# A change to a kernel

A Trainium2 kernel in raw Bass. Each change is traced through the code before it is run; then its result is given, and at the end why.

## The inputs

From the reference program:

~~~python
D_MODEL = 1024
BATCH = 1
SEQ = 1024
DEPTH = 1
DEC_BATCH = 8
DEC_SEQ = 8
PAST_LEN = 4096
PAGE_SIZE = 128
HEAD_DIM = 64
W_A = D_MODEL // 2
W_B = D_MODEL // 4
W_C = D_MODEL // 4
W_MIX = W_A + W_B + W_C
H_A = W_A // HEAD_DIM
KV_A = 2
REP_A = H_A // KV_A
Q_COLS = H_A * HEAD_DIM
KV_COLS = KV_A * HEAD_DIM
L_CMP = 32
SEL_BLOCK = 64
TOP_K = 16
N_LOCAL_FORCED = 2
FORCE_SCORE = 1.0e4
WINDOW = 512
WIN_QBLK = 128
SEL_QBLK = 64
CONV_B = 31
GN_GROUPS = 4
CONV_C = 4
LRU_BLOCKS = 4
LRU_BW = W_C // LRU_BLOCKS
LRU_C = 8.0
NUM_BUCKETS = 32
MAX_DISTANCE = 128
SM_SCALE = HEAD_DIM ** -0.5
EPS = 1e-6
NEG = -1e30
_SIZES = (Q_COLS, KV_COLS, KV_COLS, KV_COLS, KV_COLS, KV_COLS, KV_COLS, 3 * H_A, W_A, 2 * W_B, W_B, W_C, W_C)
D_IN = Q_COLS + 6 * KV_COLS + 3 * H_A + W_A + 3 * W_B + 2 * W_C
kernel_name = 'hymba_nsa_conformer_rglru_step'
~~~

The reference program's inputs, by name, type and shape:

~~~text
x_prompt: float32 [1, 1024, 1024]
x_sample: float32 [8, 8, 1024]
cache_cmp_k: float32 [1, 320, 128, 2, 64]
cache_cmp_v: float32 [1, 320, 128, 2, 64]
cache_sel_k: float32 [1, 320, 128, 2, 64]
cache_sel_v: float32 [1, 320, 128, 2, 64]
cache_win_k: float32 [1, 8, 512, 2, 64]
cache_win_v: float32 [1, 8, 512, 2, 64]
state_conv_b: float32 [1, 8, 30, 256]
state_conv_c: float32 [1, 8, 3, 256]
state_rglru: float32 [1, 8, 256]
page_table: int32 [8, 32]
rel_bias: float32 [32, 8]
g_pre: float32 [1, 1024]
g_post: float32 [1, 1024]
w_in: float32 [1, 1024, 3096]
w_out: float32 [1, 1024, 1024]
w_cmp_k: float32 [1, 32, 64]
w_cmp_v: float32 [1, 32, 64]
conv_b_w: float32 [1, 31, 256]
conv_b_b: float32 [1, 256]
gn_gain: float32 [1, 256]
gn_bias: float32 [1, 256]
w_pw_b: float32 [1, 256, 256]
conv_c_w: float32 [1, 4, 256]
conv_c_b: float32 [1, 256]
w_lru_a: float32 [1, 4, 64, 64]
b_lru_a: float32 [1, 256]
w_lru_x: float32 [1, 4, 64, 64]
b_lru_x: float32 [1, 256]
lru_lambda: float32 [1, 256]
~~~

## The kernel

This version passes the check below. Parts that the changes do not touch are left out, as marked.

~~~python
from contextlib import ExitStack
import numpy as np
import concourse.bass as bass
from concourse import mybir
F32 = mybir.dt.float32
I32 = mybir.dt.int32
ALU = mybir.AluOpType
ACT = mybir.ActivationFunctionType
X = mybir.AxisListType.X
P = 128
D = 1024
T = 1024
NB = 8
DS = 8
S = NB * DS
TOK = T + S
NT = T // P
KD = D // P
HD = 64
G = 2
R = 4
H = G * R
# ... lines 23 to 25 left out
WIN = 512
L_CMP = 32
# ... lines 28 to 31 left out
BUCKETS = 32
MAX_DIST = 128
CB_W = 31
CC_W = 4
EPS = 1e-6
NEG = -1e30
FORCE = 1e4
Q = S
CHUNKS = [(0, 384), (384, 352), (736, 352)]
def columns(widths):
    at, out = 0, {}
# ... lines 43 to 46 left out
GLU_V, GLU_G, XC, ZB, ZC, QT, KC, VC, KS, VS, KW, VW, ZA = 0, 2, 4, 6, 8, 10, 14, 15, 16, 17, 18, 19, 20
# ... lines 48 to 53 left out
NEAR = 4
BIAS_COLS = dict(cmp=NCB, near=L_CMP * NEAR, new=DS, win=WIN)
# ... lines 56 to 62 stand in the diff
    nf = np.maximum(n, 1).astype(np.float32)
    large = half + (np.log(nf / np.float32(half)) / np.float32(np.log(MAX_DIST / half)) * (BUCKETS - half)).astype(np.int32)
    return np.where(n < half, n, np.minimum(large, BUCKETS - 1))
def one_hot_tables():
    p = np.arange(P)
    dist, masked = [], []
# ... lines 69 to 71 left out
    for t in range(DS):
# ... lines 73 to 79 left out
        d = (WIN + t - (WIN // P * p[None, :] + np.arange(WIN // P)[:, None])).ravel()
        dist.append(d), masked.append((d < 0) | (d >= WIN))
# ... lines 82 to 92 stand in the diff
    def put(name, v):
        a, n = CST_AT[name]
# ... lines 95 to 105 left out
    b2, g, t, r = row // Q, row // 32 % G, row // R % DS, row % R
# ... lines 107 to 113 left out
def program(nc, dram, outs, scratch):
    with ExitStack() as ctx:
        def sb(name, shape, dt=F32):
            return ctx.enter_context(nc.sbuf_tensor(name, shape, dt))
        def sem(name):
            return ctx.enter_context(nc.semaphore(name))
        sizes = dict(stage=2 * 2048, wcmp=2048, ring=2 * D, xT=KD * TOK, proj=NPROJ * TOK)
        at, total = {}, 0
# ... lines 122 to 124 left out
        MAIN = sb("main", [P, total])
        def main(name, n=None, off=0):
            a = at[name] + off
            return MAIN[:, a:a + (sizes[name] - off if n is None else n)]
        FREE = at["proj"] + 6 * TOK
        stage = main("stage").rearrange("p (h n) -> p h n", h=2)
        wcmp = main("wcmp")
        ring = main("ring").rearrange("p (s n) -> p s n", s=2)
        xT = main("xT").rearrange("p (k t) -> p k t", k=KD)
# ... lines 134 to 142 stand in the diff
            a, n = CST_AT[name]
            return cst[:, a:a + n]
# ... lines 145 to 147 left out
        ident = c_("ident")
        pages = sb("pages", [P, NB], I32)
# ... lines 150 to 155 stand in the diff
        dec_bias = sb("dec_bias", [P, NBIAS])
        kcn = sb("kcn", [P, NB, P])
        vcn = sb("vcn", [P, NB, P])
        half = sb("half", [P, 2, P])
        ext_b = sb("ext_b", [P, 2, NB, CB_W - 1 + DS])
        ext_c = sb("ext_c", [P, 2, NB, CC_W - 1 + DS])
        h0 = sb("h0", [P, 2, NB])
# ... lines 163 to 166 left out
        w_gate = late[:, 1088:1088 + KD * 3 * H].rearrange("p (k c) -> p k c", k=KD)
        ssq = sb("ssq", [P, 9])
        rstd = sb("rstd", [P, 9])
        spl = sb("spl", [P, 2 * 8])
        cwb = sb("cwb", [P, 2 * 256 + 4 * P])
# ... lines 172 to 175 left out
        def bank(b, n=1):
            return PS[:, 512 * b:512 * (b + n)]
        ld_cst, ld_par, ld_oh, ld_rel, ld_st, ld_pg, ld_wc, ld_wbc, ld_wcmp, ld_wcmp_v = [
# ... lines 179 to 186 stand in the diff
        proj_ps = [sem(f"proj_ps{s}") for s in range(2)]
        proj_sb = [sem(f"proj_sb{s}") for s in range(2)]
        mail = [sem("mail0"), sem("mail1")]
        taken = [sem("taken0"), sem("taken1")]
        glu_sig, u_done, uc_done, conv_done, sq_ready, norm_done = [
            sem(n) for n in ("glu_sig", "u_done", "uc_done", "conv_done", "sq_ready", "norm_done")]
        bz_silu, gates_done, h_done, c_done, scan_in, silu_n = [
            sem(n) for n in ("bz_silu", "gates_done", "h_done", "c_done", "scan_in", "silu_n")]
        a_done, th_done, th_sqrt, mean_sq, rms = [sem(n) for n in ("a_done", "th_done", "th_sqrt", "mean_sq", "rms")]
        var_rt = sem("var_rt")
        st_sb, so_out, out_done = sem("st_sb"), sem("so_out"), sem("out_done")
        scan_done = sem("scan_done")
        gate_done, gates_sb = sem("gate_done"), sem("gates_sb")
        SEM = {}
        def mail_bank(m):
            return bank(6 + m % 2)
        def post(pe, m, last):
            last.then_inc(mail[m % 2], 1)
        def bank_free(eng, m):
            if m >= 2:
# ... lines 207 to 253 stand in the diff
                    pool.wait_ge(k_compressed, 1)
                    pool.dma_start(wcmp, dram["w_cmp_v"].to_broadcast([P, L_CMP * HD])).then_inc(ld_wcmp_v, 16)
                for h in range(2):
                    if n >= 1:
                        pool.wait_ge(stage_free[h], n)
# ... lines 259 to 275 stand in the diff
                act.activation(rstd[0:rows, n:n + 1], rstd[0:rows, n:n + 1], ACT.Sqrt).then_inc(rms, 1)
            for n in range(9):
                rows = P if n < NT else S
                act.wait_ge(ld_x[n], 16)
                act.drain()
# ... lines 281 to 309 stand in the diff
            act.drain()
            if step == 0:
                for c in range(2):
                    act.activation(proj[:, GLU_G + c, :], proj[:, GLU_G + c, :], ACT.Sigmoid).then_inc(glu_sig, 1)
            if step == 1:
                for c in range(2):
                    act.activation(proj[:, ZB + c, :], proj[:, ZB + c, :], ACT.Silu)
            if step == 2:
# ... lines 318 to 335 stand in the diff
            act.wait_ge(ld_par, 16)
            act.activation(spl[:, 0:2], p_("lam", 0, 2), ACT.Abs)
            act.drain()
            act.activation(spl[:, 2:4], spl[:, 0:2], ACT.Exp, scale=-1.0).then_inc(a_done, 1)
        def act_softplus_log(act):
            act.wait_ge(th_done, 1)
            act.activation(spl[:, 6:8], spl[:, 4:6], ACT.Ln).then_inc(a_done, 1)
# ... lines 343 to 351 left out
        def act_decay(act, step):
            for c in range(2):
                if step == 0:
                    act.wait_ge(scan_in, c + 1)
                    act.activation(i_gate[c], r_gate(c), ACT.Tanh, scale=spl[:, 10 + c:11 + c]).then_inc(a_done, 1)
                    act.drain()
                    act.activation(r_gate(c), r_gate(c), ACT.Exp, scale=spl[:, 12 + c:13 + c]).then_inc(a_done, 1)
                else:
                    act.wait_ge(th_done, c + 2)
                    act.activation(i_gate[c], i_gate[c], ACT.Sqrt).then_inc(th_sqrt, 1)
# ... lines 362 to 373 left out
        def act_last_states(act):
            posted(act, M_H)
            act.activation(so[0:1 + NB, 4, :], mail_bank(M_H)[0:1 + NB, 0:256], ACT.Copy).then_inc(taken[M_H % 2], 1)
            act.wait_ge(taken[M_H % 2], M_H // 2 + 1)
            act.drain().then_inc(st_sb, 1)
        def act_branch_gates(act):
            for j, (t0, n) in enumerate(CHUNKS):
                posted(act, M_G + j)
                act.activation(gates_t[0:3 * H, t0:t0 + n], mail_bank(M_G + j)[0:3 * H, 0:n], ACT.Sigmoid).then_inc(taken[(M_G + j) % 2], 1)
                act.wait_ge(taken[(M_G + j) % 2], (M_G + j) // 2 + 1)
                act.drain().then_inc(gates_sb, 1)
        def act_turn_gates(act):
            posted(act, M_GT)
            act.activation(gate_n[:, :, :], mail_bank(M_GT)[:, 0:NT * 3 * H].rearrange("p (n c) -> p n c", n=NT), ACT.Copy)
            act.activation(gate_t[:, :], mail_bank(M_GT)[0:S, NT * 3 * H:(NT + 1) * 3 * H], ACT.Copy)
            act.drain()
            act.drain().then_inc(taken[M_GT % 2], 1)
            act.drain().then_inc(gate_done, 1)
        conv = [proj[:, GLU_G + c, :] for c in range(2)]
        uu = [proj[:, GLU_V + c, :] for c in range(2)]
# ... lines 394 to 417 stand in the diff
                dve.wait_ge(sq_done, n + 1)
                dve.tensor_scalar(rstd[0:rows, n:n + 1], ssq[0:rows, n:n + 1], 1.0 / D, EPS, ALU.mult, ALU.add).then_inc(mean_sq, 1)
            def scale(n):
                rows = P if n < NT else S
# ... lines 422 to 424 left out
                dve.tensor_scalar(xn[0:rows, n, :], xn[0:rows, n, :], rstd[0:rows, n:n + 1], None, ALU.mult).then_inc(x_scaled, 1)
            def evac(n):
                w = P if n < NT else S
# ... lines 428 to 434 stand in the diff
                if n < 9:
# ... lines 436 to 438 left out
                if n >= 2:
# ... lines 440 to 462 stand in the diff
            dve.drain()
            for c in range(2):
                dve.tensor_copy(ext_b[:, c, :, CB_W - 1:], uu[c][:, T:].rearrange("p (b t) -> p b t", b=NB))
            dve.drain()
# ... lines 467 to 473 stand in the diff
        def taps(dve, dst, src, ext, width, w, b):
# ... lines 475 to 486 left out
        def dve_conv_c(dve):
            for c in range(2):
                taps(dve, uc[c], proj[:, XC + c, :], ext_c[:, c], CC_W, lambda k: p_("conv_c_w", c * CC_W + k), p_("conv_c_b", c))
            dve.drain()
            dve.drain().then_inc(uc_done, 1)
# ... lines 492 to 516 left out
        def dve_decay(dve):
            dve.wait_ge(gates_done, 1)
            for c in range(2):
                dve.tensor_tensor(uc[c], uc[c], i_gate[c], ALU.mult).then_inc(scan_in, 1)
# ... lines 521 to 526 stand in the diff
                dve.scalar_tensor_tensor(th, sq, 1.0, th, ALU.add, ALU.mult)
                dve.drain().then_inc(th_done, 1)
        def dve_scan(dve):
            for c in range(2):
                a, th, iu = r_gate(c), i_gate[c], uc[c]
# ... lines 532 to 536 left out
                dve.tensor_tensor(starts(iu), starts(iu), h0[:, c, :], ALU.add)
# ... lines 538 to 547 stand in the diff
                m = M_MEAN + k
                posted(dve, m)
                y = conv[c][:, t0:t0 + n]
                dve.tensor_tensor(y, y, mail_bank(m)[:, 0:n], ALU.subtract).then_inc(taken[m % 2], 1)
                dve.wait_ge(taken[m % 2], m // 2 + 1)
# ... lines 553 to 567 left out
        def dve_pointwise(dve):
            dve.wait_ge(bz_silu, 1)
            for k, (c, t0, n) in enumerate(CC):
                m = M_PW + k
# ... lines 572 to 638 stand in the diff
            for k, (c, t0, n) in enumerate(CC + CC):
                m = M_GATE + k
                bank_free(pe, m)
                post(pe, m, pe.matmul(mail_bank(m)[:, 0:n], (w_a if k < 6 else w_x)[:, c, :], uc[c][:, t0:t0 + n], start=True, stop=True))
# ... lines 643 to 662 left out
        def pe_last_states(pe):
            pe.wait_ge(h_done, 2)
            m = M_H
            bank_free(pe, m)
            for c in range(2):
                last = pe.transpose(mail_bank(m)[0:1 + NB, c * P:(c + 1) * P], i_gate[c][:, T - 1::DS], ident)
            post(pe, m, last)
# ... lines 670 to 683 left out
        def carve(a, n):
            return MAIN[:, a:a + n]
# ... lines 686 to 697 left out
        gap, lsum, wgt = carve(a1 + 7232, 32), carve(a1 + 7264, 16), carve(a1 + 7280, 32)
        vct = carve(a1 + 7312, P)
        ocmp = carve(a1 + 7440, R * P)
        assert a1 + 7952 <= FREE
        sc = carve(0, 2048)
        kd = carve(0, 2 * PAST).rearrange("p (b n) -> p b n", b=2)
        vd = carve(X0, 2 * PAST).rearrange("p (b n) -> p b n", b=2)
        selectors = main("wcmp", 4 * 3 * P)
        NEW = PAST
# ... lines 707 to 745 left out
        for n in names:
            assert n not in SEM
            SEM[n] = sem(n)
        kd_ld, vd_ld, kw_ld, vw_ld, dp_sb, dv = [[sem(f"{n}{b}") for b in range(2)] for n in
                                                               "kd_ld vd_ld kw_ld vw_ld dp_sb dv".split()]
        nat_sb = [sem("nat_sb0"), sem("nat_sb1")]
# ... lines 752 to 758 stand in the diff
                w = P if n < NT else S
# ... lines 760 to 863 left out
        def act_prompt_exp(act):
            act.wait_ge(SEM["cmp_max"], 1)
            act.activation(sc, sc, ACT.Exp).then_inc(SEM["cmp_exp"], 1)
# ... lines 867 to 897 left out
        def dve_decode_queries(dve):
# ... lines 899 to 901 left out
            for g in range(G):
                rows = slice(g * HD, (g + 1) * HD)
# ... lines 904 to 907 left out
        def dve_new_values(dve):
            wait_projections(dve, 10)
# ... lines 910 to 918 stand in the diff
            bank_free(pe, M_TG)
# ... lines 920 to 954 left out
        def act_decode_exp(act):
            act.wait_ge(SEM["dc_sub"], 1)
            act.activation(scd, scd, ACT.Exp).then_inc(SEM["dc_exp"], 1)
# ... lines 958 to 1259 left out
            def turn(k):
                for g in range(G):
                    pe.wait_ge(SEM["p_sb"], 2 * k + g + 1)
                    if k >= 1:
                        pe.wait_ge(SEM["t_sb"], 2 * (k - 1) + g + 1)
                    for e in range(width(k) // P):
                        last = pe.transpose(bank(4 + g)[:, e * P:(e + 1) * P], prob[:, k % 2, g, e * P:(e + 1) * P], ident)
                    last.then_inc(SEM["t_ps"], 1)
# ... lines 1268 to 1313 left out
        NC = PAST // 512
# ... lines 1315 to 1585 left out
        N_NAT = 16 + 2 * NB
# ... lines 1587 to 1595 stand in the diff
            sp.wait_ge(out_done, 16 * 3)
            sp.wait_ge(so_out, 16 * N_SO)
# ... lines 1598 to 1605 left out
        @block.scalar
# ... lines 1607 to 1644 stand in the diff
            act_prompt_turn(act)
            act_branch_a_gates(act, 2, 4)
            act_pairs(act)
            act_decode(act)
# ... lines 1649 to 1678 stand in the diff
            dve_pairs_prepare(dve)
# ... lines 1680 to 1682 left out
            dve_output(dve)
# ... lines 1684 to 1708 stand in the diff
            pe_prompt_turn(pe)
# ... lines 1710 to 1730 left out
    w_tiles = np.stack([k_major(w_in[:, c]).reshape(P, KD * P) for c in tiles])
    rows = np.concatenate([pair(0, r) for r in range(R)] + [np.arange(512, 1024)])
# ... lines 1733 to 1746 left out
               wk=np.tile(i["w_cmp_k"][0].T, (2, 1)), wv=np.tile(i["w_cmp_v"][0].T, (2, 1)))
# ... lines 1748 to 1754 left out
        "w_tiles": w_tiles,
# ... lines 1756 to 1771 left out
_OUTS = [(1, T, D), (NB, DS, D)] + [_KV_P, _KV_S] * 4 + [_WIN_P, _WIN_S] * 2 \
# ... lines 1773 to 1777 left out
    arrays, dram = {}, {}
# ... lines 1779 to 1781 left out
        dram[name] = nc.dram_tensor(f"in_{name}_dram", a.shape, mybir.dt.from_np(a.dtype), kind="ExternalInput").ap()
    outs = [nc.dram_tensor(f"out_{n}_dram", shape, F32, kind="ExternalOutput").ap() for n, shape in enumerate(_OUTS)]
    strip = nc.dram_tensor("bias_strip", (H, P, SKEW), F32, kind="Internal").ap()
# ... lines 1785 to 1788 left out
~~~

## The check

Each version is built for the chip and then run in the instruction-level simulator with its race detector on. The run must end, and the outputs must be finite and agree with the reference within bounds. A version can fail by a data race, a semaphore race, a deadlock, NaN or inf, wrong values, a read of memory that it has not written, or a refusal by the build. The simulator fills memory that was never written with NaN and refuses most reads of bytes that still belong to an earlier tile.

## Change 1, to the kernel above

~~~diff
--- before.py
+++ after.py
@@ -56,7 +56,11 @@
 OH_DEC = 8 * P
 SKEW = 3 * P
 BIAS_AT, NBIAS = columns(BIAS_COLS)
-NOH = OH_DEC + DS * NBIAS + SKEW
+OH_STRIP = OH_DEC
+OH_MASK = OH_STRIP + SKEW
+OH_TOK = OH_MASK + NBIAS
+OH_BIAS = OH_TOK + P
+NOH = OH_BIAS + 2 * NBIAS
 def bucket(dist):
     n = np.maximum(np.asarray(dist), 0)
     half = BUCKETS // 2
@@ -82,11 +86,20 @@
     strip = 2 * P - 1 - np.arange(SKEW)
     dist.append(strip), masked.append(strip < 0)
     dist, masked = np.concatenate(dist), np.concatenate(masked)
-    oh = np.zeros((BUCKETS + 1, dist.size), np.float32)
+    oh = np.zeros((BUCKETS, dist.size), np.float32)
     oh[bucket(dist), np.arange(dist.size)] = 1.0
-    oh[:BUCKETS, masked] = 0.0
-    oh[BUCKETS, masked] = 1.0
-    return oh
+    oh[:, masked] = 0.0
+    o = np.zeros((P, NOH), np.float32)
+    dec = slice(OH_DEC, OH_DEC + DS * NBIAS)
+    for at, cols in ((0, slice(0, OH_DEC)), (OH_STRIP, slice(OH_DEC + DS * NBIAS, None))):
+        n = masked[cols].size
+        o[:BUCKETS, at:at + n] = oh[:, cols]
+        o[BUCKETS, at:at + n] = masked[cols]
+    o[:DS, OH_MASK:OH_MASK + NBIAS] = masked[dec].reshape(DS, NBIAS)
+    o[:DS, OH_TOK:OH_TOK + P] = np.where(np.arange(P)[None, :] % 32 // R == np.arange(DS)[:, None], NEG, 0.0)
+    tok = oh[:, dec].reshape(BUCKETS, 2, 4, NBIAS).transpose(2, 0, 1, 3)
+    o[:, OH_BIAS:] = tok.reshape(P, 2 * NBIAS)
+    return o
 def constant_pack():
     c = np.zeros((P, NCST), np.float32)
     p = np.arange(P)[:, None]
@@ -134,9 +147,9 @@
         proj_flat = main("proj")
         proj = proj_flat.rearrange("p (c t) -> p c t", c=NPROJ)
         xn = main("proj", 9 * D).rearrange("p (n d) -> p n d", n=9)
-        oh = main("proj", NOH, 9 * D)[0:BUCKETS + 1, :]
+        oh = main("proj", NOH, 9 * D)
         states = main("proj", 4 * 256, 9 * D + NOH)
-        tok_tab = main("proj", DS * P, 10 * D + NOH)[0:BUCKETS + 1, :].rearrange("p (t q) -> p t q", t=DS)
+        tok_tab = main("proj", 2 * P, 10 * D + NOH).rearrange("p (v q) -> p v q", v=2)
         cst = sb("cst", [P, NCST])
         par = sb("par", [P, NPAR])
         def c_(name):
@@ -150,6 +163,7 @@
         row16 = sb("row16", [P, NB], I32)
         row8 = sb("row8", [P, NB, 2], I32)
         tab = sb("tab", [P, H])
+        tab4 = sb("tab4", [P, H])
         rel = sb("rel", [P, 2 * H])
         diag = sb("diag", [P, H + 1, 2 * P])
         cbias = sb("cbias", [P, H, 60])
@@ -179,8 +193,8 @@
             sem(n) for n in ("ld_cst", "ld_par", "ld_oh", "ld_rel", "ld_st", "ld_pg", "ld_wc", "ld_wbc", "ld_wcmp", "ld_wcmp_v")]
         ld_x = [sem(f"ld_x{n}") for n in range(9)]
         w_ld = [sem(f"w_ld{s}") for s in range(2)]
-        sq_done, x_scaled, x_turned, xt_done, tab_done, oh_used = [
-            sem(n) for n in ("sq_done", "x_scaled", "x_turned", "xt_done", "tab_done", "oh_used")]
+        sq_done, x_scaled, x_turned, xt_done, tab_done, pads_done = [
+            sem(n) for n in ("sq_done", "x_scaled", "x_turned", "xt_done", "tab_done", "pads_done")]
         startup_evac, strip_out, strip_in = sem("startup_evac"), sem("strip_out"), sem("strip_in")
         rows_ready, stage_ld, stage_free = sem("rows_ready"), [sem("stage_ld0"), sem("stage_ld1")], [sem("stage_free0"), sem("stage_free1")]
         k_compressed = sem("k_compressed")
@@ -207,47 +221,54 @@
                 eng.wait_ge(taken[m % 2], m // 2)
         def posted(eng, m):
             eng.wait_ge(mail[m % 2], m // 2 + 1)
-        counts = dict(ST=2, G=3, GT=1, GATE=12, MEAN=6, VAR=6, H=1, PW=6, KT=2, VC=1, PC=4, TG=1, DC=1, IMP=1, DPT=1, MASK=1, VN=2)
+        counts = dict(TB=2, DB=2, STC=1, GATE=12, G=3, GT=1, H=1, STB=1, MEAN=6, VAR=6, PW=6, KT=2, VC=1, PC=4, TG=1, DC=1, IMP=1, DPT=1, MASK=1, VN=2)
         first, total_mail = columns(counts)
-        M_ST, M_G, M_GT, M_GATE, M_MEAN, M_VAR, M_H, M_PW, M_KT, M_VC, M_PC, M_TG, M_DC, M_IMP, M_DPT, M_MASK, M_VN = [first[n][0] for n in counts]
+        (M_TB, M_DB, M_STC, M_GATE, M_G, M_GT, M_H, M_STB, M_MEAN, M_VAR, M_PW,
+         M_KT, M_VC, M_PC, M_TG, M_DC, M_IMP, M_DPT, M_MASK, M_VN) = [first[n][0] for n in counts]
+        PORDER = [2, 0, 1, 3, 4, 5, 6, 7, 8, 9, 10, 11]
         CC = [(c, t0, n) for c in range(2) for t0, n in CHUNKS]
         block = ctx.enter_context(nc.Block())
         def sp_startup(sp):
             sp.dma_start(cst[:, :], dram["constants"]).then_inc(ld_cst, 16)
-            for n in range(NT):
+            for n in range(3):
+                sp.dma_start(xn[:, n, :], dram["x_prompt"][n * P:(n + 1) * P, :]).then_inc(ld_x[n], 16)
+            for s in range(2):
+                sp.dma_start(ring[:, s, :], dram["w_tiles"][2 * PORDER[0] + s]).then_inc(w_ld[s], 16)
+            for n in range(3, NT):
                 sp.dma_start(xn[:, n, :], dram["x_prompt"][n * P:(n + 1) * P, :]).then_inc(ld_x[n], 16)
             sp.dma_start(xn[0:S, 8, :], dram["x_sample"]).then_inc(ld_x[8], 16)
-            for s in range(2):
-                sp.dma_start(ring[:, s, :], dram["w_tiles"][s]).then_inc(w_ld[s], 16)
-            sp.wait_ge(startup_evac, 5)
+        def sp_strip(sp):
+            sp.wait_ge(startup_evac, 4)
             sp.dma_start(scratch["strip"], strip[0:H, :].rearrange("h (o c) -> h o c", o=1).to_broadcast([H, P, SKEW])).then_inc(strip_out, 16)
+        def sp_skew(sp):
             sp.wait_ge(strip_out, 16)
             sp.dma_start(diag[:, 1:, :], scratch["skewed"]).then_inc(strip_in, 16)
         def sp_project(sp, a, b):
-            with sp.Fori(a, b) as i:
+            for n in range(a, b):
                 for s in range(2):
-                    sp.wait_ge(proj_ps[s], i)
-                    sp.dma_start(ring[:, s, :], dram["w_tiles"][bass.ds(i * 2 + s, 1)].rearrange("a p n -> (a p) n")).then_inc(w_ld[s], 16)
+                    sp.wait_ge(proj_ps[s], n)
+                    sp.dma_start(ring[:, s, :], dram["w_tiles"][2 * PORDER[n] + s]).then_inc(w_ld[s], 16)
         def sp_states(sp):
             sp.dma_start(outs[15][0, :, 0:CB_W - 1 - DS, :], dram["state_conv_b"][:, DS:, :]).then_inc(out_done, 16)
             sp.wait_ge(st_sb, 1)
-            sp.dma_start(outs[14][0, 0], so[0:CB_W - 1, 0, :]).then_inc(so_out, 16)
-            sp.dma_start(outs[15][0, :, CB_W - 1 - DS:, :], so[0:S, 1, :]).then_inc(so_out, 16)
-            sp.wait_ge(st_sb, 2)
             sp.dma_start(outs[16][0, 0], so[0:3, 2, :]).then_inc(so_out, 16)
             for b in range(NB):
                 sp.dma_start(outs[17][0, b], so[b * DS + DS - 3:(b + 1) * DS, 3, :]).then_inc(so_out, 16)
-            sp.wait_ge(st_sb, 3)
+            sp.wait_ge(st_sb, 2)
             sp.dma_start(outs[18][0], so[0:1, 4, :]).then_inc(so_out, 16)
             sp.dma_start(outs[19][0], so[1:1 + NB, 4, :]).then_inc(so_out, 16)
+            sp.wait_ge(st_sb, 3)
+            sp.dma_start(outs[14][0, 0], so[0:CB_W - 1, 0, :]).then_inc(so_out, 16)
+            sp.dma_start(outs[15][0, :, CB_W - 1 - DS:, :], so[0:S, 1, :]).then_inc(so_out, 16)
         strip = late[:, 0:SKEW]
         gates_t = proj[:, 18, :]
         so = proj_flat[0:S, 22 * TOK:22 * TOK + 5 * 256].rearrange("p (a c) -> p a c", a=5)
         def pool_startup(pool):
             pool.memset(cbias[:, :, 0:24], 0.0)
-            pool.memset(cbias[:, :, 32:60], NEG).then_inc(tab_done, 1)
+            pool.memset(cbias[:, :, 32:60], NEG).then_inc(pads_done, 1)
         def pool_compress(pool):
             pool.wait_ge(rows_ready, 1)
+            pool.wait_ge(ld_x[8], 16)
             for n in range(2 * NB):
                 src = dram["cmp_k"] if n < NB else dram["cmp_v"]
                 if n == NB:
@@ -259,17 +280,20 @@
                     pool.indirect_dma_start(stage[:, h, :], None, src,
                                             bass.IndirectOffsetOnAxis(row8[:, n % NB, h:h + 1], 0)).then_inc(stage_ld[h], 16)
         def act_startup(act):
-            act.dma_start(rel[0:BUCKETS, 0:H], dram["rel_bias"]).then_inc(ld_rel, 16)
-            act.dma_start(rel[0:BUCKETS, H:2 * H], dram["rel_bias"][BUCKETS - 1:BUCKETS, :].to_broadcast([BUCKETS, H])).then_inc(ld_rel, 16)
+            for u in range(4):
+                act.dma_start(rel[u * BUCKETS:(u + 1) * BUCKETS, 0:H], dram["rel_bias"]).then_inc(ld_rel, 16)
+            act.dma_start(rel[:, H:2 * H], dram["rel_bias"][BUCKETS - 1:BUCKETS, :].to_broadcast([P, H])).then_inc(ld_rel, 16)
             act.dma_start(pages[:, :], dram["pages"]).then_inc(ld_pg, 16)
             act.dma_start(par[:, :], dram["parameters"]).then_inc(ld_par, 16)
-            act.dma_start(oh, dram["one_hot"]).then_inc(ld_oh, 16)
-            act.dma_start(wcmp, dram["w_cmp_k"].to_broadcast([P, L_CMP * HD])).then_inc(ld_wcmp, 16)
-            act.dma_start(states[0:120, 0:512].rearrange("p (a c) -> p a c", a=2), dram["state_conv_b"].rearrange("(a b) t c -> (b t) a c", a=2)).then_inc(ld_st, 16)
-            act.dma_start(states[0:24, 512:768], dram["state_conv_c"]).then_inc(ld_st, 16)
-            act.dma_start(states[0:NB, 768:1024], dram["state_rglru"]).then_inc(ld_st, 16)
-            act.dma_start(w_gate[:, :, :], dram["w_gate"]).then_inc(ld_wc, 16)
-            act.dma_start(cwb[:, :], dram["w_small"]).then_inc(ld_wbc, 16)
+            def loads():
+                act.dma_start(oh[:, OH_BIAS:], dram["one_hot"][:, OH_BIAS:]).then_inc(ld_oh, 16)
+                act.dma_start(oh[0:BUCKETS + 1, 0:OH_BIAS], dram["one_hot"][0:BUCKETS + 1, 0:OH_BIAS]).then_inc(ld_oh, 16)
+                act.dma_start(states[0:120, 0:512].rearrange("p (a c) -> p a c", a=2), dram["state_conv_b"].rearrange("(a b) t c -> (b t) a c", a=2)).then_inc(ld_st, 16)
+                act.dma_start(states[0:24, 512:768], dram["state_conv_c"]).then_inc(ld_st, 16)
+                act.dma_start(states[0:NB, 768:1024], dram["state_rglru"]).then_inc(ld_st, 16)
+                act.dma_start(wcmp, dram["w_cmp_k"].to_broadcast([P, L_CMP * HD])).then_inc(ld_wcmp, 16)
+                act.dma_start(cwb[:, :], dram["w_small"]).then_inc(ld_wbc, 16)
+                act.dma_start(w_gate[:, :, :], dram["w_gate"]).then_inc(ld_wc, 16)
             def root(n):
                 rows = P if n < NT else S
                 act.wait_ge(mean_sq, n + 1)
@@ -281,29 +305,38 @@
                 act.activation(late[0:rows, 0:D], xn[0:rows, n, :], ACT.Square, accum_out=ssq[0:rows, n:n + 1]).then_inc(sq_done, 1)
                 if n >= 1:
                     root(n - 1)
+                if n == 4:
+                    loads()
             root(8)
-            act.wait_ge(oh_used, 1)
-            act.wait_ge(tab_done, 2)
-            act.activation(cbias[:, :, 24:32], bank(6)[:, 448:512].rearrange("p (x h) -> p h x", h=H), ACT.Copy).then_inc(startup_evac, 1)
-            act.activation(dec_bias[:, 0:NBIAS - WIN], bank(4)[:, 0:NBIAS - WIN], ACT.Copy).then_inc(startup_evac, 1)
-            act.activation(dec_bias[:, NBIAS - WIN:], bank(5), ACT.Copy).then_inc(startup_evac, 1)
-            act.activation(h0[:, :, :], bank(6)[:, 432:448].rearrange("p (c b) -> p c b", c=2), ACT.Copy).then_inc(startup_evac, 1)
+        def act_tables(act):
+            posted(act, M_TB)
+            act.wait_ge(pads_done, 1)
             act.wait_ge(sq_done, 9)
-            act.activation(strip[0:H, :], bank(6)[0:H, 0:SKEW], ACT.Copy, scale=-1.0).then_inc(startup_evac, 1)
-            act.activation(ext_c[:, :, :, 0:CC_W - 1], bank(6)[:, 384:432].rearrange("p (c b t) -> p c b t", c=2, b=NB), ACT.Copy).then_inc(startup_evac, 1)
-            for c in range(2):
-                last = act.activation(ext_b[:, c, :, 0:CB_W - 1],
-                                      bank(7)[:, 240 * c:240 * (c + 1)].rearrange("p (b t) -> p b t", b=NB), ACT.Copy)
-            last.then_inc(startup_evac, 1)
-            for s in range(2):
-                act.activation(spl[:, 14 + s:15 + s], c_("page4"), ACT.Copy).then_inc(proj_sb[s], 1)
+            b = mail_bank(M_TB)
+            act.activation(strip[0:H, :], b[0:H, 0:SKEW], ACT.Copy, scale=-1.0).then_inc(startup_evac, 1)
+            act.activation(cbias[:, :, 24:32], b[:, 448:512].rearrange("p (x h) -> p h x", h=H), ACT.Copy).then_inc(startup_evac, 1)
+            act.activation(h0[:, :, :], b[:, 432:448].rearrange("p (c b) -> p c b", c=2), ACT.Copy).then_inc(startup_evac, 1)
+            act.activation(ext_c[:, :, :, 0:CC_W - 1], b[:, 384:432].rearrange("p (c b t) -> p c b t", c=2, b=NB), ACT.Copy).then_inc(startup_evac, 1)
+            act.wait_ge(startup_evac, 4)
+            act.drain().then_inc(taken[M_TB % 2], 1)
+            posted(act, M_TB + 1)
+            b = mail_bank(M_TB + 1)
+            act.activation(ext_b[:, 0, :, 0:CB_W - 1], b[:, 0:240].rearrange("p (b t) -> p b t", b=NB), ACT.Copy).then_inc(startup_evac, 1)
+            act.activation(ext_b[:, 1, :, 0:CB_W - 1], b[:, 240:480].rearrange("p (b t) -> p b t", b=NB), ACT.Copy).then_inc(startup_evac, 1)
+            act.wait_ge(startup_evac, 6)
+            act.drain().then_inc(taken[(M_TB + 1) % 2], 1)
+            posted(act, M_DB)
+            act.activation(dec_bias[:, 0:NBIAS - WIN], mail_bank(M_DB)[:, 0:NBIAS - WIN], ACT.Copy).then_inc(taken[M_DB % 2], 1)
+            posted(act, M_DB + 1)
+            act.activation(dec_bias[:, NBIAS - WIN:], mail_bank(M_DB + 1), ACT.Copy).then_inc(taken[(M_DB + 1) % 2], 1)
         def act_project(act, a, b):
-            with act.Fori(a, b) as i:
+            n0, n1 = CHUNKS[0][1], CHUNKS[1][1]
+            for n in range(a, b):
                 for s in range(2):
-                    act.wait_ge(proj_ps[s], i + 1)
-                    n0, n1 = CHUNKS[0][1], CHUNKS[1][1]
-                    act.activation(proj_flat[:, bass.ds(i * 2 * TOK + s * TOK, n0)], bank(3 * s)[:, 0:n0], ACT.Copy)
-                    act.activation(proj_flat[:, bass.ds(i * 2 * TOK + (s * TOK + n0), 2 * n1)].rearrange("p (c n) -> p c n", c=2),
+                    o = proj[:, 2 * PORDER[n] + s, :]
+                    act.wait_ge(proj_ps[s], n + 1)
+                    act.activation(o[:, 0:n0], bank(3 * s)[:, 0:n0], ACT.Copy)
+                    act.activation(o[:, n0:].rearrange("p (c n) -> p c n", c=2),
                                    bank(3 * s + 1, 2).rearrange("p (c n) -> p c n", c=2)[:, :, 0:n1], ACT.Copy)
                     act.drain().then_inc(proj_sb[s], 1)
         def act_bc_inputs(act, step):
@@ -318,18 +351,12 @@
                 for c in range(2):
                     act.activation(proj[:, ZC + c, :], proj[:, ZC + c, :], ACT.Silu)
                 act.drain().then_inc(bz_silu, 1)
-        def act_states(act):
-            posted(act, M_ST)
-            act.activation(so[0:CB_W - 1, 0, :], mail_bank(M_ST)[0:CB_W - 1, 0:256], ACT.Copy)
-            act.activation(so[0:S, 1, :], mail_bank(M_ST)[0:S, 256:512], ACT.Copy)
+        def act_states(act, m, a, rows):
+            posted(act, m)
+            act.activation(so[0:rows, a, :], mail_bank(m)[0:rows, 0:256], ACT.Copy)
+            act.activation(so[0:S, a + 1, :], mail_bank(m)[0:S, 256:512], ACT.Copy)
             act.drain()
-            act.drain().then_inc(taken[0], 1)
-            act.drain().then_inc(st_sb, 1)
-            posted(act, M_ST + 1)
-            act.activation(so[0:3, 2, :], mail_bank(M_ST + 1)[0:3, 0:256], ACT.Copy)
-            act.activation(so[0:S, 3, :], mail_bank(M_ST + 1)[0:S, 256:512], ACT.Copy)
-            act.drain()
-            act.drain().then_inc(taken[1], 1)
+            act.drain().then_inc(taken[m % 2], 1)
             act.drain().then_inc(st_sb, 1)
         r_gate = lambda c: proj[:, XC + c, :]
         def act_softplus(act):
@@ -394,24 +421,28 @@
         uc = [proj[:, 16 + c, :] for c in range(2)]
         i_gate = [proj[:, 19 + c, :] for c in range(2)]
         scr2 = [proj[:, 21, :], scr]
-        def dve_startup(dve):
-            dve.wait_ge(ld_rel, 32)
-            dve.memset(tab[BUCKETS:BUCKETS + 1, :], NEG)
-            dve.tensor_tensor(tab[0:BUCKETS, :], rel[0:BUCKETS, 0:H], rel[0:BUCKETS, H:2 * H], ALU.subtract)
-            dve.memset(tok_tab, 0.0)
-            dve.drain()
-            for t in range(DS):
-                for b2 in range(2):
-                    dve.tensor_copy(tok_tab[:, t, b2 * Q:(b2 + 1) * Q].rearrange("p (g t r) -> p g t r", g=G, r=R)[:, :, t, :],
-                                    tab[0:BUCKETS + 1, :].rearrange("p (g r) -> p g r", g=G))
+        def dve_rows(dve):
+            dve.wait_ge(ld_pg, 16)
             dve.wait_ge(ld_cst, 16)
-            dve.drain().then_inc(tab_done, 1)
-            dve.wait_ge(ld_pg, 16)
             dve.tensor_scalar(row16[:, :], pages[:, :], 4.0, c_("page4"), ALU.mult, ALU.add)
             dve.drain()
             for h in range(2):
                 last = dve.tensor_scalar(row8[:, :, h], row16[:, :], 2.0, float(h), ALU.mult, ALU.add)
             last.then_inc(rows_ready, 1)
+        def dve_tables(dve):
+            dve.wait_ge(ld_rel, 80)
+            dve.memset(tab[BUCKETS:BUCKETS + 1, :], NEG)
+            dve.tensor_tensor(tab[0:BUCKETS, :], rel[0:BUCKETS, 0:H], rel[0:BUCKETS, H:2 * H], ALU.subtract)
+            dve.tensor_tensor(tab4[:, :], rel[:, 0:H], rel[:, H:2 * H], ALU.subtract)
+            dve.memset(tok_tab, 0.0)
+            dve.drain()
+            for t in range(DS):
+                u = slice(t % 4 * BUCKETS, (t % 4 + 1) * BUCKETS)
+                for b2 in range(2):
+                    dve.tensor_copy(tok_tab[u, t // 4, b2 * Q:(b2 + 1) * Q].rearrange("p (g t r) -> p g t r", g=G, r=R)[:, :, t, :],
+                                    tab4[u, :].rearrange("p (g r) -> p g r", g=G))
+            dve.drain().then_inc(tab_done, 1)
+        def dve_startup(dve):
             dve.wait_ge(ld_par, 16)
             def square(n):
                 rows = P if n < NT else S
@@ -428,7 +459,7 @@
                 for h in range(2):
                     m = 2 * n + h
                     dve.wait_ge(x_turned, m + 1)
-                    src = bank(m % 4).rearrange("p (k t) -> p k t", k=4)[:, :, 0:w]
+                    src = bank(6 + m % 2).rearrange("p (k t) -> p k t", k=4)[:, :, 0:w]
                     g = p_("g_pre", 4 * h, 4).rearrange("p (k o) -> p k o", o=1).to_broadcast([P, 4, w])
                     dve.tensor_tensor(xT[:, 4 * h:4 * h + 4, n * P:n * P + w], src, g, ALU.mult).then_inc(xt_done, 1)
             for n in range(11):
@@ -440,23 +471,27 @@
                     evac(n - 2)
         def dve_compress(dve, v, b0, b1):
             dst = vcn if v else kcn
-            dve.wait_ge(ld_wcmp_v if v else ld_wcmp, 16)
             w = wcmp.rearrange("p (j d) -> p j d", j=L_CMP)
-            with dve.Fori(b0, b1) as b:
+            for b in range(b0, b1):
+                if b == 0:
+                    dve.wait_ge(ld_wcmp_v if v else ld_wcmp, 16)
                 for h in range(2):
-                    dve.wait_ge(stage_ld[h], 16 * b + 16 * (NB * v + 1))
+                    dve.wait_ge(stage_ld[h], 16 * (b + NB * v + 1))
                     for g in range(G):
                         rows = stage[:, h, :].rearrange("p (j g d) -> p j g d", j=16, g=G)[:, :, g, :]
                         dve.tensor_tensor(rows, rows, w[:, 16 * h:16 * h + 16, :], ALU.mult)
                     dve.drain()
-                    dve.tensor_reduce(half[:, h, :], stage[:, h, :].rearrange("p (j c) -> p c j", j=16), X, ALU.add).then_inc(stage_free[h], 1)
-                dve.drain()
-                dve.tensor_tensor(dst[:, bass.ds(b, 1), :].rearrange("p o c -> p (o c)"), half[:, 0, :], half[:, 1, :], ALU.add)
+                    for n in (1024, 512, 256):
+                        dve.tensor_tensor(stage[:, h, 0:n], stage[:, h, 0:n], stage[:, h, n:2 * n], ALU.add)
+                        dve.drain()
+                    dve.tensor_tensor(half[:, h, :], stage[:, h, 0:P], stage[:, h, P:2 * P], ALU.add).then_inc(stage_free[h], 1)
+                dve.drain()
+                dve.tensor_tensor(dst[:, b, :], half[:, 0, :], half[:, 1, :], ALU.add)
                 dve.drain()
             if b1 == NB:
                 dve.drain().then_inc(k_compressed, 1)
         def dve_u(dve):
-            dve.wait_ge(startup_evac, 7)
+            dve.wait_ge(startup_evac, 6)
             for c in range(2):
                 dve.wait_ge(glu_sig, c + 1)
                 dve.tensor_tensor(uu[c], uu[c], proj[:, GLU_G + c, :], ALU.mult)
@@ -467,7 +502,8 @@
             dve.drain().then_inc(u_done, 1)
         def dve_xc(dve):
             for s in range(2):
-                dve.wait_ge(proj_sb[s], 1 + 3)
+                dve.wait_ge(proj_sb[s], PORDER.index(2) + 1)
+            dve.wait_ge(startup_evac, 4)
             for c in range(2):
                 dve.tensor_copy(ext_c[:, c, :, CC_W - 1:], proj[:, XC + c, T:].rearrange("p (b t) -> p b t", b=NB))
             dve.drain()
@@ -521,6 +557,7 @@
             for c in range(2):
                 a, th, iu = r_gate(c), i_gate[c], uc[c]
                 dve.wait_ge(a_done, 2 + 2 * (c + 1))
+                dve.wait_ge(strip_out, 16)
                 sq = scr
                 dve.tensor_tensor(sq, a, a, ALU.mult)
                 dve.drain()
@@ -538,10 +575,11 @@
                 dve.memset(starts(a), 0.0)
                 dve.drain()
                 dve.tensor_tensor_scan(th, a, iu, 0.0, ALU.mult, ALU.add).then_inc(h_done, 1)
-                dve.drain()
-                if c == 0:
-                    dve.wait_ge(bz_silu, 1)
-                dve.tensor_tensor(proj[:, ZC + c, :], proj[:, ZC + c, :], th, ALU.mult)
+        def dve_scan_gated(dve):
+            dve.wait_ge(bz_silu, 1)
+            dve.wait_ge(h_done, 2)
+            for c in range(2):
+                dve.tensor_tensor(proj[:, ZC + c, :], proj[:, ZC + c, :], i_gate[c], ALU.mult)
             dve.drain().then_inc(scan_done, 1)
         def dve_mean(dve):
             for k, (c, t0, n) in enumerate(CC):
@@ -572,67 +610,97 @@
                 posted(dve, m)
                 z = proj[:, ZB + c, t0:t0 + n]
                 dve.tensor_tensor(z, z, mail_bank(m)[:, 0:n], ALU.mult).then_inc(taken[m % 2], 1)
-        TABLES_AT = 5
         def pe_tables(pe):
-            pe.wait_ge(ld_oh, 16)
-            pe.wait_ge(tab_done, 2)
+            pe.wait_ge(ld_oh, 32)
+            pe.wait_ge(tab_done, 1)
+            pe.wait_ge(ld_st, 48)
+            pe.wait_ge(xt_done, 18)
             K = BUCKETS + 1
+            b = mail_bank(M_TB)
+            pe.matmul(b[0:H, 0:SKEW], tab[0:K, :], oh[0:K, OH_STRIP:OH_STRIP + SKEW], start=True, stop=True)
             for n in range(8):
-                pe.matmul(bank(6)[:, 448 + n * H:448 + (n + 1) * H], oh[:, n * P:(n + 1) * P], tab[0:K, :], start=True, stop=True)
-            for first, n, b in ((0, NBIAS - WIN, 4), (NBIAS - WIN, WIN, 5)):
-                for t in range(DS):
-                    a = OH_DEC + t * NBIAS + first
-                    pe.matmul(bank(b)[:, 0:n], tok_tab[:, t, :], oh[:, a:a + n], start=(t == 0), stop=(t == DS - 1))
-            pe.matmul(bank(6)[0:H, 0:SKEW], tab[0:K, :], oh[:, NOH - SKEW:], start=True, stop=True)
-            pe.wait_ge(ld_st, 48)
+                pe.matmul(b[:, 448 + n * H:448 + (n + 1) * H], oh[0:K, n * P:(n + 1) * P], tab[0:K, :], start=True, stop=True)
             for c in range(2):
-                cols = slice(c * P, (c + 1) * P)
-                pe.transpose(bank(6)[:, 384 + 24 * c:408 + 24 * c], states[0:24, 512 + c * P:512 + (c + 1) * P], ident[0:24, 0:24])
-                pe.transpose(bank(6)[:, 432 + NB * c:440 + NB * c], states[0:NB, 768 + c * P:768 + (c + 1) * P], ident[0:NB, 0:NB])
+                pe.transpose(b[:, 384 + 24 * c:408 + 24 * c], states[0:24, 512 + c * P:512 + (c + 1) * P], ident[0:24, 0:24])
+                last = pe.transpose(b[:, 432 + NB * c:440 + NB * c], states[0:NB, 768 + c * P:768 + (c + 1) * P], ident[0:NB, 0:NB])
+            post(pe, M_TB, last)
+            b = mail_bank(M_TB + 1)
+            for c in range(2):
                 for a in range(2):
-                    last = pe.transpose(bank(7)[:, 240 * c + 120 * a:240 * c + 120 * (a + 1)],
+                    last = pe.transpose(b[:, 240 * c + 120 * a:240 * c + 120 * (a + 1)],
                                         states[0:120, 256 * a + c * P:256 * a + (c + 1) * P], ident[0:120, 0:120])
-            last.then_inc(oh_used, 1)
+            post(pe, M_TB + 1, last)
+            for m, first, n in ((M_DB, 0, NBIAS - WIN), (M_DB + 1, NBIAS - WIN, WIN)):
+                bank_free(pe, m)
+                b = mail_bank(m)[:, 0:n]
+                pe.matmul(b, oh[0:DS, OH_TOK:OH_TOK + P], oh[0:DS, OH_MASK + first:OH_MASK + first + n], start=True, stop=False)
+                for v in range(2):
+                    a = OH_BIAS + v * NBIAS + first
+                    last = pe.matmul(b, tok_tab[:, v, :], oh[:, a:a + n], start=False, stop=(v == 1))
+                post(pe, m, last)
         def pe_startup(pe):
             pe.wait_ge(ld_cst, 16)
-            for n in range(9):
-                if n == TABLES_AT:
-                    pe_tables(pe)
+            def turn(n):
                 pe.wait_ge(x_scaled, n + 1)
                 rows = P if n < NT else S
                 for h in range(2):
                     m = 2 * n + h
-                    if m >= 4:
-                        pe.wait_ge(xt_done, m - 3)
+                    if m >= 2:
+                        pe.wait_ge(xt_done, m - 1)
                     for k in range(4):
                         kk = 4 * h + k
-                        last = pe.transpose(bank(m % 4)[:, k * P:k * P + rows], xn[0:rows, n, kk * P:(kk + 1) * P], ident[0:rows, 0:rows])
+                        last = pe.transpose(bank(6 + m % 2)[:, k * P:k * P + rows], xn[0:rows, n, kk * P:(kk + 1) * P], ident[0:rows, 0:rows])
                     last.then_inc(x_turned, 1)
-            pe.wait_ge(xt_done, 18)
+            def chunk(s, j):
+                t0, n = CHUNKS[j]
+                pe.wait_ge(xt_done, 2 * ((t0 + n - 1) // P) + 2)
+                pe.wait_ge(w_ld[s], 16)
+                for k in range(KD):
+                    last = pe.matmul(bank(3 * s + j)[:, 0:n], ring[:, s, k * P:(k + 1) * P], xT[:, k, t0:t0 + n], start=(k == 0), stop=(k == KD - 1))
+                if j == 2:
+                    last.then_inc(proj_ps[s], 1)
+            for n in range(3):
+                turn(n)
+            chunk(0, 0)
+            turn(3)
+            chunk(1, 0)
+            turn(4)
+            turn(5)
+            chunk(0, 1)
+            turn(6)
+            chunk(1, 1)
+            turn(7)
+            turn(8)
+            chunk(0, 2)
+            chunk(1, 2)
         def pe_project(pe, a, b):
-            with pe.Fori(a, b) as i:
+            for n in range(a, b):
                 for s in range(2):
-                    pe.wait_ge(w_ld[s], i * 16 + 16)
-                    pe.wait_ge(proj_sb[s], i + 1)
-                    for j, (t0, n) in enumerate(CHUNKS):
+                    pe.wait_ge(w_ld[s], 16 * (n + 1))
+                    pe.wait_ge(proj_sb[s], n)
+                    for j, (t0, w) in enumerate(CHUNKS):
                         for k in range(KD):
-                            last = pe.matmul(bank(3 * s + j)[:, 0:n], ring[:, s, k * P:(k + 1) * P],
-                                             xT[:, k, t0:t0 + n], start=(k == 0), stop=(k == KD - 1))
+                            last = pe.matmul(bank(3 * s + j)[:, 0:w], ring[:, s, k * P:(k + 1) * P],
+                                             xT[:, k, t0:t0 + w], start=(k == 0), stop=(k == KD - 1))
                     last.then_inc(proj_ps[s], 1)
-        def pe_states(pe):
-            pe.wait_ge(startup_evac, 7)
-            pe.wait_ge(u_done, 1)
-            b = mail_bank(M_ST)
-            for c in range(2):
-                pe.transpose(b[0:CB_W - 1, c * P:(c + 1) * P], uu[c][:, T - CB_W + 1:T], ident)
-                last = pe.transpose(b[0:S, 256 + c * P:256 + (c + 1) * P], uu[c][:, T:], ident)
-            post(pe, M_ST, last)
-            b = mail_bank(M_ST + 1)
+        def pe_states_c(pe):
+            for s in range(2):
+                pe.wait_ge(proj_sb[s], PORDER.index(2) + 1)
+            b = mail_bank(M_STC)
+            bank_free(pe, M_STC)
             for c in range(2):
                 x = proj[:, XC + c, :]
                 pe.transpose(b[0:3, c * P:(c + 1) * P], x[:, T - 3:T], ident)
                 last = pe.transpose(b[0:S, 256 + c * P:256 + (c + 1) * P], x[:, T:], ident)
-            post(pe, M_ST + 1, last)
+            post(pe, M_STC, last)
+        def pe_states_b(pe):
+            pe.wait_ge(u_done, 1)
+            b = mail_bank(M_STB)
+            bank_free(pe, M_STB)
+            for c in range(2):
+                pe.transpose(b[0:CB_W - 1, c * P:(c + 1) * P], uu[c][:, T - CB_W + 1:T], ident)
+                last = pe.transpose(b[0:S, 256 + c * P:256 + (c + 1) * P], uu[c][:, T:], ident)
+            post(pe, M_STB, last)
         def pe_gates(pe):
             pe.wait_ge(ld_wbc, 16)
             pe.wait_ge(uc_done, 1)
@@ -752,7 +820,7 @@
         xo_ld, y_st = [sem(f"xo_ld{b}") for b in range(3)], [sem(f"y_st{b}") for b in range(3)]
         def wait_projections(eng, i=NPROJ // 2):
             for s in range(2):
-                eng.wait_ge(proj_sb[s], 1 + i)
+                eng.wait_ge(proj_sb[s], i)
         def pe_natural(pe):
             wait_projections(pe)
             for n in range(9):
@@ -910,9 +978,9 @@
             for k, c in enumerate((VS, VW)):
                 dve.tensor_copy(vnt.rearrange("p (b k t) -> p b k t", b=NB, k=2)[:, :, k, :], proj[:, c, T:].rearrange("p (b t) -> p b t", b=NB))
             dve.drain().then_inc(SEM["vnt_ready"], 1)
-        def act_selectors(act):
-            act.wait_ge(k_compressed, 2)
-            act.dma_start(selectors, dram["selectors"]).then_inc(SEM["ld_sel"], 16)
+        def sp_selectors(sp):
+            sp.wait_ge(k_compressed, 2)
+            sp.dma_start(selectors, dram["selectors"]).then_inc(SEM["ld_sel"], 16)
         def pe_decode_cmp(pe):
             pe.wait_ge(SEM["ld_sel"], 16)
             pe.wait_ge(gate_done, 1)
@@ -1587,9 +1655,14 @@
         @block.sync
         def _(sp):
             sp_startup(sp)
-            sp_project(sp, 1, 9)
+            sp_project(sp, 1, 2)
+            sp_strip(sp)
+            sp_project(sp, 2, 3)
+            sp_skew(sp)
+            sp_project(sp, 3, 9)
             sp_states(sp)
             sp_project(sp, 9, 12)
+            sp_selectors(sp)
             sp_natural(sp)
             sp_decode(sp)
             sp_output(sp)
@@ -1607,38 +1680,41 @@
         def _(act):
             act_startup(act)
             act_softplus(act)
-            act_project(act, 0, 2)
-            act_bc_inputs(act, 0)
             act_softplus_log(act)
-            act_project(act, 2, 4)
-            act_states(act)
-            act_branch_gates(act)
-            act_turn_gates(act)
-            act_bc_inputs(act, 1)
-            act_project(act, 4, 5)
+            act_project(act, 0, 1)
+            act_tables(act)
+            act_project(act, 1, 2)
+            act_states(act, M_STC, 2, 3)
             act_gates(act)
             act_decay(act, 0)
+            act_decay(act, 1)
+            act_project(act, 2, 3)
+            act_bc_inputs(act, 0)
+            act_branch_gates(act)
+            act_project(act, 3, 4)
+            act_turn_gates(act)
+            act_last_states(act)
+            act_bc_inputs(act, 1)
+            act_states(act, M_STB, 0, CB_W - 1)
+            act_project(act, 4, 5)
             act_bc_inputs(act, 2)
-            act_project(act, 5, 6)
-            act_decay(act, 1)
-            act_project(act, 6, 7)
+            act_project(act, 5, 7)
             act_squares(act)
             act_project(act, 7, 8)
             act_var(act)
+            act.wait_ge(scan_done, 1)
+            act_project(act, 8, 9)
             act_swish(act)
-            act_last_states(act)
-            act.wait_ge(scan_done, 1)
-            act_project(act, 8, 10)
+            act_project(act, 9, 10)
             act_decode_keys(act)
             act_prompt_values(act)
-            act_prompt_exp(act)
-            act_selectors(act)
             act.wait_ge(SEM["bc_done"], 1)
             act_project(act, 10, 11)
-            act_decode_exp(act)
+            act_prompt_exp(act)
             act_branch_a_gates(act, 0, 2)
             act.wait_ge(so_out, 16 * N_SO)
             act_project(act, 11, 12)
+            act_decode_exp(act)
             act_decode_turn(act)
             act_masks(act)
             natural(act, 0)
@@ -1649,30 +1725,36 @@
             act_output(act)
         @block.vector
         def _(dve):
+            dve_rows(dve)
             dve_startup(dve)
+            dve_tables(dve)
             dve_softplus(dve)
-            dve_compress(dve, 0, 0, NB)
+            dve_compress(dve, 0, 0, 1)
+            dve_xc(dve)
+            dve_conv_c(dve)
+            dve_softplus_end(dve)
+            dve_compress(dve, 0, 1, 3)
+            dve_decay(dve)
+            dve_scan(dve)
+            dve_compress(dve, 0, 3, 5)
             dve_u(dve)
             dve_conv_b(dve, 0)
-            dve_softplus_end(dve)
-            dve_xc(dve)
-            dve_conv_c(dve)
             dve_conv_b(dve, 1)
-            dve_decay(dve)
-            dve_compress(dve, 1, 0, 1)
-            dve_scan(dve)
-            dve_compress(dve, 1, 1, 3)
+            dve_scan_gated(dve)
+            dve_compress(dve, 0, 5, 7)
             dve_mean(dve)
-            dve_compress(dve, 1, 3, 5)
+            dve_compress(dve, 0, 7, NB)
+            dve_compress(dve, 1, 0, 2)
             dve_var(dve)
-            dve_compress(dve, 1, 5, 6)
+            dve_prompt_blocks(dve)
+            dve_compress(dve, 1, 2, 3)
             dve_pointwise(dve)
             dve.drain().then_inc(SEM["bc_done"], 1)
-            dve_prompt_blocks(dve)
-            dve_compress(dve, 1, 6, NB)
+            dve_compress(dve, 1, 3, 5)
             dve_prompt_cmp(dve)
             dve_decode_queries(dve)
             dve_prompt_norm(dve)
+            dve_compress(dve, 1, 5, NB)
             dve_decode_cmp(dve)
             dve_select(dve)
             dve_new_values(dve)
@@ -1684,25 +1766,26 @@
         @block.tensor
         def _(pe):
             pe_startup(pe)
-            pe_project(pe, 0, 4)
-            pe_states(pe)
+            pe_tables(pe)
+            pe_project(pe, 1, 2)
+            pe_states_c(pe)
+            pe_gates(pe)
+            pe_project(pe, 2, 3)
             pe_branch_gates(pe)
+            pe_project(pe, 3, 4)
             pe_turn_gates(pe)
-            pe_project(pe, 4, 5)
-            pe_gates(pe)
-            pe_project(pe, 5, 7)
+            pe_last_states(pe)
+            pe_states_b(pe)
+            pe_project(pe, 4, 7)
             pe_mean(pe)
             pe_project(pe, 7, 8)
             pe_var(pe)
-            pe_last_states(pe)
-            pe_project(pe, 8, 9)
+            pe_project(pe, 8, 10)
             pe_pointwise(pe)
-            pe_project(pe, 9, 10)
             pe_decode_keys(pe)
             pe_prompt_blocks(pe)
-            pe_project(pe, 10, 11)
+            pe_project(pe, 10, 12)
             pe_decode_cmp(pe)
-            pe_project(pe, 11, 12)
             pe_importance(pe)
             pe_masks(pe)
             pe_natural(pe)
~~~

### Trace

1. The hunks, in order.
- `NOH` shrinks, with new regions `OH_STRIP`, `OH_MASK`, `OH_TOK`, `OH_BIAS`; the host table becomes [128, NOH].
- `oh` spans 128 partitions; `tok_tab` becomes [128, 2, 128]; new `tab4`.
- `oh_used` gives way to `pads_done`; mail numbering gains TB, DB, STC, STB; `PORDER` puts pair 2 first.
- SP: ring loads earlier, `sp_strip` and `sp_skew` split off, loops unrolled, state stores reordered.
- Pool: `pads_done`, and a wait on `ld_x[8]`.
- ACT: five `rel` loads, deferred `loads()`, `act_tables`, unrolled `act_project`, parametrised `act_states`; the priming of `proj_sb` is removed.
- DVE: `dve_rows`, `dve_tables`, x transposes read from banks 6/7, tree add in `dve_compress`, new waits, `dve_scan_gated`.
- PE: `pe_tables` through mail banks, the first projection inside `pe_startup`, `pe_states_c`, `pe_states_b`.
- `wait_projections` drops the 1; the selector load moves to SP; four of the five programs are reordered.

2. Load counts. `ld_rel` gets five DMAs, 80, and `dve.wait_ge(ld_rel, 80)` matches. `ld_oh` gets two, waited at 32; `ld_st` three, waited at 48. `startup_evac` gets four increments, an ACT wait at 4, then two more and a wait at 6. `sp_strip` and `dve_xc` wait at 4, `dve_u` at 6. All agree.

3. Mail parity. M_TB=0, M_DB=2, M_STC=4, M_GATE=5..16, M_G=17..19, M_GT=20, M_H=21, M_STB=22, M_MEAN=23..28, M_VAR=29..34, M_PW=35..40, M_KT=41. PE issues them in that order in the printed program. Mail 0 uses bank 6; `act.drain().then_inc(taken[M_TB % 2], 1)` gives taken0=1, which `bank_free(pe, 2)` needs. Mail 4 needs taken0=2, given by the first `dec_bias` copy. Mail 22 needs taken0=11, from `act_turn_gates`, which ACT runs before `act_states(act, M_STB, ...)`. ACT consumes G, GT, H, STB in ascending order.

4. Banks in `pe_startup`. Transposes m=0..17 alternate banks 6 and 7; m=2 waits `xt_done` 1, m=17 waits 16, so the evacuation of m-2 is complete each time. `chunk(s,0)` reads tokens 0..383 and waits 2*2+2=6; chunk 1 ends at token 735, tile 5, waits 12; chunk 2 ends at 1087, tile 8, waits 18. Projections use banks 0..5 only. `pe_tables` waits `xt_done` 18 before it reuses banks 6 and 7.

5. Projection counts. Trip 0 raises `proj_ps[s]` to 1. SP trip 1 waits 1, trip 11 waits 11. PE trip n waits `w_ld` 16(n+1) and `proj_sb` n; without priming, ACT trip n leaves `proj_sb` at n+1. `dve_xc` waits `PORDER.index(2) + 1` = 1, the trip that writes XC, columns 4 and 5. `wait_projections` loses the same 1.

6. Does trip 0 or 1 overwrite `xn`, `oh` or `states` too early? `xn` is proj[0:9216], and `oh` starts at 9216, inside column 8. Trip 0 writes 4352..6528, after `proj_ps` 1, which follows `xt_done` 18, so `xn` is dead. Trips 1..3 write columns 0..3 and 6..7, below 8704. Trip 4 reaches 8704 and up, and its matmuls follow `pe_tables` on PE. NBIAS is left out, but NOH falls from 8 to 3 times NBIAS plus 128, so `uc` (column 16) and `i_gate` are further away than before.

7. The new decode bias. The mask matmul contracts 8 partitions with start=True and gives NEG times the mask of token t = row % 32 // 4. Then two matmuls contract over (u, bucket), token v*4+u, and `tok_tab[u, t // 4, ...]` with u = t % 4 matches the host `transpose(2, 0, 1, 3)`. The copies start at partitions 0, 32, 64, 96, single input each. `memset(tab[32:33])` and both subtractions precede `dve.drain()` and `tab_done`. The values are consistent.

8. The tree add halves 2048 to 1024, 512, 256, then 128, with j outermost, each with a drain between; in the first three adds the output equals the first input and the second is disjoint. `stage_ld[h]` waits run 16, 32, ... 256 over 16 trips in ascending order.

9. `dve_scan` loses `dve.drain()` after `tensor_tensor_scan`. The scan for c=1 touches other columns, and `dve_scan_gated` waits `h_done` 2 before it reads `i_gate`. The remaining lines of that loop are left out.

10. Can the reorder deadlock at start? DVE `dve_compress(0,0,1)` needs `stage_ld`, hence `rows_ready` and `ld_x[8]`, and `ld_wcmp`, issued at ACT n=4. `dve_softplus` follows `dve_tables`, and ACT's `act_softplus_log` waits `th_done` before trip 0; PE needs `tab_done` only after `pe_startup`. `dve_decay` needs `gates_done`, whose matmuls need `uc_done`, earlier on DVE, and `strip_out`, from `sp_strip` after SP trip 1. No cycle appears.

11. `a_done` and `th_done`. ACT: softplus 1, log 2, decay 3..6; DVE waits 4 and 6, then raises `th_done` to 2 and 3, which `act_decay(act, 1)` waits. `act_decay` step 0 reads `spl[:, 10:14]`, ordered through `scan_in`, since `dve_softplus_end` precedes `dve_decay`.

12. Is XC overwritten while PE still transposes it? `r_gate` aliases XC and is written after mail 5; PE posts mail 4 before it, and ACT runs `act_states(act, M_STC, ...)` before `act_gates`. `dve_conv_c` has finished by `uc_done`. That closes.

13. Is trip 1 complete before `dve_u` reads GLU_V? `glu_sig` comes from `act_bc_inputs(act, 0)`, after trips 1 and 2, each closed by `act.drain()`, and the function starts with a drain.

14. `st_sb` order on ACT is STC, H, STB, and `sp_states` stores rows 2/3, row 4, rows 0/1 at 1, 2, 3. Each increment follows drains. SP reaches `sp_states` after trip 8's load, which needs `proj_ps` 8, not `st_sb`. `so` lives in columns 22 and 23, written by trip 11 after `so_out`.

15. Trip 8 writes columns 16 and 17 (`uc`) after `scan_done`. Trip 9 writes 18 and 19: `gates_t`, read by mail 20, and `i_gate[0]`, read by mail 21 and `dve_scan_gated`; all precede. PE `pe_project(pe, 8, 10)` now comes before `pe_pointwise`: trip 9 needs `proj_sb` 9, from ACT trip 8, which precedes `act_swish`. `dve_scan_gated` needs `bz_silu`, from ACT after trip 4, with mail 22 needing `u_done`, earlier on DVE. No cycle.

16. Late stage. Trip 10 waits `bc_done`; `dve_prompt_blocks` now precedes `dve_pointwise`, and its waits are left out; KC is column 14, trip 7, which is early enough. `sp_selectors` waits `k_compressed` 2 after all ring loads, so PE trips 10 and 11 do not depend on it, and `pe_decode_cmp` follows them. `act_prompt_exp` precedes trip 11 and needs `dve_prompt_cmp`, ahead of the last compress. The waits that free `sc` over `stage` and `xT` are left out.

17. `strip` in `late` is written after `sq_done` 9 and the added `strip_out` wait guards `scr`. `w_gate` starts at 1088, clear of `late[:, 0:D]`.

18. The printed lines show no fault certain or possible. The riskiest new access is the reuse of banks 6 and 7 by `pe_tables` after the x transposes, closed by `pe.wait_ge(xt_done, 18)`, with the DB mails closed by `bank_free`. The version is expected to pass.

Verdict before the run: it passes the check (chance of passing: 57 in 100).

### Result

The version failed with a data race.

~~~text
RaceCondition: Single-core race (core 0)
WRITE(main) without proper synchronization with prior op WRITE(main) that updates stage_ld0 to 224, but this WRITE only waited on stage_ld0 >= 208. The prior op is SDMA packets on SWDGE queue 0 (qPoolDynamic) engines 0,1,2,3,4,5,6,7,8,9,10,11,12,13,14,15 (#27 on engine 0).
Prior Instruction I-348 :  PL DMACopy out=[dt.float32@main_set:[[43008, 128], [1, 2048]]] in=[dt.float32@in_cmp_v_dram_set:[[2048, 2560], [1, 2048]], dt.int32@row8_set+10:[[16, 128], [1, 1]], R[Pool_last_index_346]] queue=qPoolDynamic mode=Copy oob_is_err=True cce_op=AluOpType.bypass single_packet=False ant_dge_precooked=False  update:S[stage_ld0]+=16
Current Instruction I-2608 : DVE TensorTensor wait:S[mail0]>=23 out=[dt.float32@main_set:[[43008, 128], [1, 256]]] in=[dt.float32@PS_set+3072:[[4096, 128], [32, 2], [64, 4], [1, 32]], dt.float32@cbias_set+28:[[480, 128], [60, 8], [1, 32]]] op=AluOpType.add 
~~~

## Trying a fix

The prior write is Pool's gather for n = 13: `cmp_v`, `row8_set+10` is batch 5, h = 0. It raises `stage_ld0` to 16*14 = 224. The current DVE write adds `cbias` to bank 6 and writes 256 columns of `sc`, likely in `dve_prompt_cmp`. `sc = carve(0, 2048)` is `stage[:, 0, :]`. `dve_compress(dve, 1, 3, 5)` ends having waited for 16*(4 + 8 + 1) = 208; its thirteenth `stage_free[0]` lets Pool launch that gather. The change moved the final value batches behind `dve_prompt_norm`, where they stood before `dve_prompt_cmp`. A repair must both consume batches 5 to 7 and order their gathers before `sc` is written. A bare wait for 224 would let scores overwrite batch 5, so the compression itself has to come first.

~~~diff
--- before.py
+++ after.py
@@ -1751,9 +1751,8 @@
             dve_pointwise(dve)
             dve.drain().then_inc(SEM["bc_done"], 1)
-            dve_compress(dve, 1, 3, 5)
+            dve_compress(dve, 1, 3, NB)
             dve_prompt_cmp(dve)
             dve_decode_queries(dve)
             dve_prompt_norm(dve)
-            dve_compress(dve, 1, 5, NB)
             dve_decode_cmp(dve)
             dve_select(dve)
~~~

DVE now waits for `stage_ld[0]` and `stage_ld[1]` at 256 and finishes with `stage` before `dve_prompt_cmp` writes `sc`. Pool has no later `cmp_v` gather. Each batch is still compressed once, and `k_compressed` still reaches 2. The extra calls need only Pool loads and `stage_free`, so no cycle appears. The risk is a second fault in left-out late code, especially reuse of `xT` or `kd`, which the first race may have hidden. Chance of passing: 77 in 100.

The patched version passed the check.

The pass confirms that finishing all value batches before `dve_prompt_cmp` closes the reported race, and no second fault showed; the patched version was not run on a chip. The patch cures the fault: `stage` is spent before `sc` is written. It gives up the change's placing of value batches 5 to 7 behind the prompt scores, and keeps the rest. The body of `dve_prompt_cmp` is left out; that the reported write stands there is inferred, and the message's wait for `mail0` 23 fits it, since that is mail 44, the first of the PC mails. The try's "A repair must" is too strong: carving `sc` from other bytes that are free at that time would also keep the two uses apart. The feared reuse of `xT` or `kd` was a guess at left-out lines.

## Why change 1 failed

The rule comes from the message: a write over a DMA's destination must follow that DMA's completion, unless the DMA is itself ordered after the write. Before the change `dve_compress(dve, 1, 6, NB)`, just above `dve_prompt_cmp(dve)`, took DVE through all 16 gathers of each half, so no gather was in flight and no value rows were unread. By the code a chip is harmed in either order: the rows and the scores are both still to be read, and one overwrites the other.

The trace in hindsight. Step 16 stood on the fault: it noted `dve_prompt_cmp` "ahead of the last compress", then closed with "The waits that free `sc` over `stage` and `xT` are left out." It assumed that a hidden wait could protect the alias. The printed code rules that out: the released gather fills `stage[:, 0, :]` with rows that `dve_compress(dve, 1, 5, NB)` reads later on DVE itself, so no wait inside `dve_prompt_cmp` makes both uses valid. Only a wait on Pool could hold the gather back, and the printed loop of `pool_compress` waits for `stage_free[h]` alone before it. The patched version needs no new wait, only the earlier call.

The mention of `xT` is false: `sc` ends at element 2048, and by the order in `sizes` `xT` starts at 8192. Step 8 counted the `stage_ld` waits but never placed the count reached so far against the first use of `sc`. Step 18, which saw "no fault certain or possible", is false.

To carry over. When a change reorders calls on one engine in a kernel that carves several names from one buffer, check for each moved call, and for each call that it passes, that the earlier tenant of its bytes has finished its last trip, or cannot start its next one before the new tenant is done. This includes a DMA refill that the previous trip's free signal has already released.
